# A change to a kernel

A Trainium2 kernel in raw Bass. Each change is traced through the code before it is run; then its result is given, and at the end why.

## The inputs

From the reference program:

~~~python
D_MODEL = 1024
BATCH = 1
SEQ = 512
DEPTH = 1
DEC_BATCH = 8
DEC_SEQ = 1
PAST_LEN = 2048
PAGE_SIZE = 128
HEAD_DIM = D_MODEL // 16
NSA_HEADS = 8
NSA_KV_HEADS = 2
NSA_GROUP = NSA_HEADS // NSA_KV_HEADS
MLSTM_HEADS = 4
POOL_GROUPS = 4
NSA_W = NSA_HEADS * HEAD_DIM
KV_W = NSA_KV_HEADS * HEAD_DIM
MLSTM_W = MLSTM_HEADS * HEAD_DIM
POOL_W = POOL_GROUPS * HEAD_DIM
MIX_W = NSA_W + MLSTM_W + POOL_W
IN_SPLITS = (NSA_W, 6 * KV_W, 3 * NSA_HEADS, 3 * MLSTM_W, 2 * MLSTM_HEADS, MLSTM_W, POOL_W)
IN_W = NSA_W + 6 * KV_W + 3 * NSA_HEADS + 3 * MLSTM_W + 2 * MLSTM_HEADS + MLSTM_W + POOL_W
CMP_STRIDE = 16
CMP_LEN = 2 * CMP_STRIDE
SLC_BLOCK = 64
SLC_RATIO = SLC_BLOCK // CMP_STRIDE
N_SEL = 16
WINDOW = 512
Q_BLOCK = 128
MLSTM_CHUNK = 64
POOL_WINDOWS = (2, 4, 8, 16)
POOL_STATE = 15
D_FF = 2816
FFN_CONV = 3
RMS_EPS = 1e-6
NEG = -1e30
FORCE = 1e6
kernel_name = 'hybrid_nsa_mlstm_pool_decoder_step'
~~~

The reference program's inputs, by name, type and shape:

~~~text
x_prompt: float32 [1, 512, 1024]
x_sample: float32 [8, 1, 1024]
cache_k: float32 [1, 160, 128, 2, 2, 64]
cache_v: float32 [1, 160, 128, 2, 2, 64]
cache_win_k: float32 [1, 8, 512, 2, 64]
cache_win_v: float32 [1, 8, 512, 2, 64]
state_mlstm_C: float32 [1, 8, 4, 64, 64]
state_mlstm_n: float32 [1, 8, 4, 64]
state_mlstm_m: float32 [1, 8, 4]
state_pool: float32 [1, 8, 15, 256]
state_ffn_conv: float32 [1, 8, 2, 5632]
page_table: int32 [8, 16]
c_prompt: float32 [1, 1024]
c_sample: float32 [8, 1024]
norm1_g: float32 [1, 1024]
norm2_g: float32 [1, 1024]
ada_w: float32 [1, 1024, 6144]
ada_b: float32 [1, 6144]
w_in: float32 [1, 1024, 2592]
nsa_cmp_pos: float32 [1, 2, 32, 64]
nsa_cmp_w: float32 [1, 2, 64, 64]
nsa_cmp_b: float32 [1, 2, 64]
mlstm_gate_b: float32 [1, 8]
pool_w: float32 [1, 4, 64, 64]
pool_scale: float32 [1, 256]
w_out: float32 [1, 1024, 1024]
ffn_w_up: float32 [1, 1024, 5632]
ffn_conv_w: float32 [1, 3, 5632]
ffn_conv_b: float32 [1, 5632]
ffn_w_down: float32 [1, 2816, 1024]
final_g: float32 [1024]
~~~

## The kernel

This version passes the check below. Parts that the changes do not touch are left out, as marked.

~~~python
from contextlib import ExitStack
import numpy as np
import concourse.bass as bass
from concourse import mybir
F32 = mybir.dt.float32
F32R = mybir.dt.float32r
I32 = mybir.dt.int32
ALU = mybir.AluOpType
ACT = mybir.ActivationFunctionType
AX = mybir.AxisListType.X
P = 128
D = 1024
KD = D // P
S = 512
NB = 8
T = S + NB
# ... lines 17 to 19 left out
NH = 8
PAGE = 128
NPG = 16
NPHYS = 160
HALF = NPG // 2
NCB = 127
NCP = S // 16 - 1
# ... lines 27 to 30 left out
SCALE = HD ** -0.5
# ... lines 32 to 43 left out
def _layout(parts):
    at, out = 0, {}
# ... lines 46 to 49 left out
PAR, NPAR = _layout([("g1", 8), ("g2", 8), ("gf", 8), ("ada_b", 48), ("conv_w", 132), ("conv_b", 44), ("pool_s", 2),
                     ("wpos", 64), ("bk", 1), ("gate_b", 1), ("igb", 1), ("fgb", 1), ("c", 72),
                     ("cw", 256), ("bv", 128), ("pw", 256), ("mn", 64), ("mm", 1)])
CON, NCON = _layout([("ident", 128), ("ones", 128), ("mean", 128), ("cq", 128), ("ct", 128), ("cadd", 124), ("cmul", 124),
# ... lines 54 to 67 left out
ITEMS = PART1 + PART2 + LATE
# ... lines 69 to 73 left out
def places():
    out = []
    for g in range(NSLOT):
        turn = (g - N_A) % (RAW + EXTRA)
        if g < EARLY:
            out.append(("early", g))
        elif g >= NMAIN:
            out.append(("early", g - NMAIN))
        elif N_A <= g < len(PART1) and turn >= RAW:
            out.append(("extra", turn - RAW))
        elif N_A <= g < len(PART1):
            out.append(("raw", (N_A + turn) % RAW))
        else:
            out.append(("raw", g % RAW))
    return out
TOKEN_ITEMS = [n for n, (kind, t, _) in enumerate(PART1) if kind == "in" and t >= N_FM]
PLACE = places()
BEFORE = [max((o for o in range(g) if PLACE[o] == PLACE[g]), default=None) for g in range(NSLOT)]
def events(first, last):
    soft = {9: "slc_exp", 18: "flip"}
    out, pend = [], []
    for n in range(first, last):
        kind, t, _ = PART1[n]
        out.append(("lin", n))
        out += pend
# ... lines 99 to 110 stand in the diff
            out += pend
            pend = []
    return out + pend
EVENTS_A, EVENTS_B = events(0, N_A), events(N_A, len(PART1))
def trunk_kernel(nc, xT, wst, par_d, con_d, hot_d, ltri_d, pt_d, cacheA, cacheV, winK, winV, mC, mst, plst, ffst,
                 o_y, o_fm, o_vn, o_st, o_snv, o_wk, o_wv, o_C, o_m, o_pool, o_sC, o_sn, o_sm, o_spool, o_ffp, o_ffs):
    with ExitStack() as ctx:
        def sb(name, shape, dt=F32):
            return ctx.enter_context(nc.sbuf_tensor(name, shape, dt))
        def sem(name):
            return ctx.enter_context(nc.semaphore(name))
        base = -(-nc.sbuf_base // 32) * 32
        arena = sb("arena", [P, 30210])
        def at(name, col, shape, dt=F32):
            return nc.alloc_sbuf_tensor_at(name, shape, dt, offset=base + 4 * col)
        mix = arena[:, 0:4160].rearrange("p (k n) -> p k n", k=KD)
        hR = at("hR", 4160, [P, 2, KD, T], F32R)
        fR = at("fR", 12480, [P, 2, FH, T], F32R)
        big = arena[:, 12480:27464]
        pT = big[:, 0:17 * T].rearrange("p (t n) -> p t n", t=17)
        pages = big[:, 17 * T:17 * T + 2 * HALF * 384].rearrange("p (s j n) -> p s j n", s=2, j=HALF)
        early = [v[:, g * D:(g + 1) * D] for v in (big, arena[:, 4160:12480]) for g in range(EARLY // 2)]
        extra = [arena[:, 4160 + at:4160 + at + D] for at in (1024, 2048, 6144)]
# ... lines 134 to 150 left out
        qs = sb("qs", [P, NB, NH])
        sall_all = sb("sall", [P, NPG * P + NB])
        sall = sall_all[0:64, :]
        scm = sb("scm", [64, P])
        vc = sb("vc", [P, NB, P])
        ptt = sb("ptt", [1, NB * NPG], I32)
        def lay(at, parts):
            out = []
            for n in parts:
# ... lines 160 to 166 stand in the diff
        sn, gN, cout, smr, cst = lay(27464, [1152, 96, 260, 214, 1024])
        gN = gN.rearrange("p (i n) -> p i n", i=ST)
        cout = cout.rearrange("p (h n) -> p h n", h=4)
        tmpv = cst
        KEEP = 4160
        ctmp, kN, wj, dt_, wk, hN, r36, mro, hot = lay(KEEP, [1024, 1024, 1280, 1024, 256, 1024, 512, 512, HOT])
        mrow = arena[:, KEEP + 7168:KEEP + 8192].rearrange("p (a n) -> p a n", a=2)
        kN = kN.rearrange("p (t i n) -> p t i n", t=2, i=ST)
        dt_ = dt_.rearrange("p (a n) -> p a n", a=2)
        wj = (wj, arena[:, 0:1280])
        wk = [v.rearrange("p (j n) -> p j n", j=ST) for v in (wk, arena[:, 1280:1536])]
        hN = hN.rearrange("p (i n) -> p i n", i=ST)
        lfo, zro, bro = sq[:, 0, 0:S], sq[:, 1, 0:S], rstd[:, 0:S]
        pr, prT = lay(KEEP, [2048, 2048])
        md, pc = arena[:, KEEP + 5120:KEEP + 6144], arena[:, KEEP + 7168:KEEP + 7168 + 32 * NCP]
        mds = arena[:, KEEP + 8192:KEEP + 8208]
# ... lines 183 to 187 left out
        zp = (arena[:, KEEP + 3072:KEEP + 3072 + 15 + S], arena[:, 1400:1400 + 15 + S])
        swin, ptS = lay(12480 + 17 * T + NB * S, [520, (NPG + ST + 3) * 64])
        rank, simp, sel = lay(0, [NSB * NSB, 136, 4 * 34])
# ... lines 191 to 195 left out
        yab, sil, ffst_t = lay(0, [2 * T, T, 704])
        ffo_s, ffo_p, zb = lay(23920, [704, 88, 2 * (T + 2)])
# ... lines 198 to 202 left out
        lateT = arena[:, 2264:2264 + D]
        kct = sb("kct", [P, P])
        pcT = sb("pcT", [P, 2, P])
        vcp = sb("vcp", [P, P])
        pooled = sb("pooled", [P, 2, P])
# ... lines 208 to 215 left out
        zsum = sb("zsum", [P, 2, NB])
        mout = sb("mout", [4, 2])
        mv = sb("mv", [P, 32])
        qc = sb("qc", [P, 16])
# ... lines 220 to 225 stand in the diff
        ssx = sb("ssx", [64, 16])
        ps = ctx.enter_context(nc.psum_tensor("ps", [P, 8, 512], F32))
        def con_(name, a=0, b=None, rows=P):
            at, n = CON[name]
            return con[0:rows, at + a:at + (n if b is None else b)]
        def par_(name, a=0, b=None, lo=0, hi=P):
            at, n = PAR[name]
            return par[lo:hi, at + a:at + (n if b is None else b)]
        ident = con_("ident")
# ... lines 235 to 249 left out
        cache_landed = [sem(f"cache_landed{i}") for i in range(2)]
        vcache_landed = [sem(f"vcache_landed{i}") for i in range(2)]
        win_landed, vwin_landed = sem("win_landed"), [sem(f"vwin_landed{i}") for i in range(2)]
        vmul_ready, vmul_used = sem("vmul_ready"), sem("vmul_used")
# ... lines 254 to 260 left out
        silu_exp, silu_ready = sem("silu_exp"), sem("silu_ready")
        xn_ready, h_sample = sem("xn_ready"), sem("h_sample")
        evac_act, evac_dve = sem("evac_act"), sem("evac_dve")
        qs_ready = sem("qs_ready")
# ... lines 265 to 271 stand in the diff
                                                        sem("rt_evac"))
        act_step = sem("act_step")
        bc_evac = sem("bc_evac")
# ... lines 275 to 302 left out
        def raw_slot(g):
            kind, i = PLACE[g]
            return raw[:, i] if kind == "raw" else (early if kind == "early" else extra)[i].rearrange("p (k n) -> p k n", k=KD)
        def landed(g):
            kind, i = PLACE[g]
# ... lines 308 to 310 left out
        def raw_wait(eng, g):
            kind, i = PLACE[g]
# ... lines 313 to 321 left out
        OFF = [0, 512, 896, 1152]
        block = ctx.enter_context(nc.Block())
        @block.sync
        def _(sp):
# ... lines 326 to 336 left out
            def load_half(i):
                b, s = i // 2, i % 2
                if i >= 2:
                    sp.wait_ge(comp_done, i - 1)
                    sp.wait_ge(slc_scored, i - 1)
                for j, pg in enumerate(page_numbers(i)):
                    sp.dma_start(pages[:, s, j, :], cacheA[bass.ds(pg, 1), :, :].rearrange("a p n -> (a p) n"))\
                      .then_inc(cache_landed[s], 16)
# ... lines 345 to 356 left out
            sp.wait_ge(comp_done, 2 * NB)
# ... lines 358 to 448 left out
        def _(pool):
            G = nc.gpsimd
            pool.dma_start(ptt[:, :], pt_d).then_inc(table_landed, 16)
            nc.gpsimd.memset(qs[:, :, :], 0.0).then_inc(memset_done, 1)
            nc.gpsimd.memset(vm[:, :, :, HD:HD + 1], 1.0).then_inc(memset_done, 1)
# ... lines 454 to 466 stand in the diff
                ins.then_inc(pool_step, 1)
                pool.wait_ge(pool_step, chain[0])
            def pool_heads():
# ... lines 470 to 512 left out
        def _(pe):
            mm = nc.tensor.matmul
            def norm_sum(k):
                pe.wait_ge(sq_ready, k + 1)
                mm(ps[:, 4, 0:TH], con_("mean"), sq[:, k % 2, 0:TH], start=(k == 0), stop=(k == KD - 1))
                mm(ps[:, 5, 0:TH], con_("mean"), sq[:, k % 2, TH:T], start=(k == 0), stop=(k == KD - 1)).then_inc(sq_used, 1)
            def norm_total(n):
                pe.wait_ge(sum_ready, n * (KD - 1))
                mm(ps[:, 4, 0:TH], con_("mean"), rstd[:, 0:TH], start=True, stop=True)
                mm(ps[:, 5, 0:TH], con_("mean"), rstd[:, TH:T], start=True, stop=True).then_inc(total_done, 1)
            PASSES = [(0, 0), (0, 1), (1, 0)]
            def product(n):
                kind, t, chunks = ITEMS[n]
                a = 2 * (n % 2)
                if kind == "ada":
                    raw_wait(pe, n)
                    for k in range(KD):
                        last = mm(ps[strips[k % 4], a, 0:P], sc[:, k, :], raw_slot(n)[:, k, :], start=(k < 4), stop=(k >= 4))
                    last.then_inc(slot_done, 1)
                    return
                for j in range(chunks):
# ... lines 534 to 537 left out
                    if (kind, t) in (("in", 0), ("out", 0), ("up", 0)):
                        v = ("in", "out", "up").index(kind)
                        pe.wait_ge(h_hi, v * KD + j + 1)
                        pe.wait_ge(h_lo, v * KD + j + 1)
                    if kind in ("down0", "down1") and t == 0:
                        pe.wait_ge(f_lo, FH * (kind == "down1") + j + 1)
                    src = fR if kind[:4] == "down" else hR
                    for q, (wp, hp) in enumerate(PASSES):
                        for half in range(2):
                            last = mm(ps[:, a + half, 0:TH], wR[:, i % 2, wp, k, :], src[:, hp, j, half * TH:(half + 1) * TH],
                                      start=(j == 0 and q == 0), stop=(j == chunks - 1 and q == 2))
                    if k == KD - 1:
                        last.then_inc(slot_done, 1)
                    elif j == chunks - 1:
# ... lines 552 to 557 stand in the diff
            count = {"slc": 0, "turn": 0}
            def step(ev):
                if ev[0] == "lin":
                    n = ev[1]
# ... lines 562 to 571 left out
                elif ev[0] == "turn":
                    n = ev[1]
# ... lines 574 to 576 left out
                    mm(ps[:, 2 * (n % 2) + 1, 0:9], turned(n, count["turn"]), fold[:, 0:9], start=True, stop=True).then_inc(turn_done, 1)
                    count["turn"] += 1
                elif ev[0] == "tokens":
                    n = ev[1]
                    pe.wait_ge(evac_act, n + 1)
                    v = sq[:, n % 2, :]
                    for i in range(ST):
                        nc.tensor.transpose(ps[:, 2 * (n % 2), i * P:(i + 1) * P], v[:, i * P:(i + 1) * P], ident)
                    nc.tensor.transpose(ps[0:NB, 2 * (n % 2) + 1, 0:P], v[:, S:T], ident).then_inc(tokens_done, 1)
                elif ev[0] == "slc":
                    _, b, s = ev
                    pe.wait_ge(cache_landed[s], 16 * HALF * (b + 1))
                    pe.wait_ge(qs_ready, 1)
# ... lines 590 to 599 stand in the diff
                    for c in range(NPG):
                        nc.tensor.transpose(ps[:, 4 + c // 8, (c % 8) * 64:(c % 8 + 1) * 64], sall[:, c * P:(c + 1) * P],
                                            ident[0:64, 0:64])
                    for c in range(ST):
                        nc.tensor.transpose(ps[:, 6, c * 64:(c + 1) * 64], swin[0:64, c * P:(c + 1) * P], ident[0:64, 0:64])
                    nc.tensor.transpose(ps[0:NCB, 7, 0:64], scm[:, 0:NCB], ident[0:64, 0:64])
                    nc.tensor.transpose(ps[0:NB, 7, 64:128], sall[:, NPG * P:NPG * P + NB], ident[0:64, 0:64])
                    nc.tensor.transpose(ps[0:NB, 7, 128:192], swin[0:64, S:S + NB], ident[0:64, 0:64]).then_inc(spT_done, 1)
                elif ev[0] == "blocks":
                    b = ev[1]
# ... lines 610 to 624 stand in the diff
            pe.wait_ge(tokens_evac, len(TOKEN_ITEMS))
            pe.wait_ge(turn_evac, 16)
            pe.wait_ge(blocks_evac, NB)
            pe.wait_ge(cmp_evac, NB)
            pe.wait_ge(slc_evac, NE)
            for t in range(2):
                for i in range(ST):
                    last = nc.tensor.transpose(ps[:, 4 + t, i * P:(i + 1) * P], pT[:, T_MK + t, i * P:(i + 1) * P], ident)
            last.then_inc(kn_T, 1)
            for c, t in enumerate([T_MQ, T_MQ + 1, T_MK, T_MK + 1, T_G]):
                last = nc.tensor.transpose(ps[0:NB, c // 4, (c % 4) * P:(c % 4 + 1) * P], sT[:, t, :], ident)
            last.then_inc(sn_T, 1)
            for i in range(ST):
                last = nc.tensor.transpose(ps[:, 3, i * P:(i + 1) * P], pT[:, T_G, i * P:(i + 1) * P], ident)
            last.then_inc(g_T, 1)
            pe.wait_ge(pooled_ready, NB + 1)
            mm(ps[:, 6, 0:NCP], par_("cw", 0, P), pooled[:, 0, 0:NCP], start=True, stop=True)
            mm(ps[0:NCP, 6, P:2 * P], pooled[:, 1, 0:NCP], par_("cw", P, 2 * P), start=True, stop=False)
            mm(ps[0:NCP, 6, P:2 * P], con_("ones", 0, NCP, 1), par_("bv", hi=1), start=False, stop=True).then_inc(blocks_done, 1)
            def window_scores(q):
# ... lines 645 to 648 left out
                for j in range(4):
                    last = mm(ps[strips[j], 2, :], qs[:, 4 * q:4 * q + 4, :], kwin[:, 4 * q + j, :], start=True, stop=True)
                last.then_inc(wsc_done, 1)
            pe.wait_ge(sn_evac, 1)
            pe.wait_ge(blocks_evac, NB + 1)
            for c in range(4 * ST):
# ... lines 655 to 657 left out
                at = (c % 8) * 2 * NCP
                last = mm(ps[:, r // 2, at:at + 2 * NCP], pT[:, r, i * P:(i + 1) * P], kct[:, 64:64 + 2 * NCP],
# ... lines 660 to 663 left out
            for i in range(ST):
                last = nc.tensor.transpose(ps[:, 5, i * 36:(i + 1) * 36], r36[0:36, i * P:(i + 1) * P], ident[0:36, 0:36])
# ... lines 666 to 668 left out
            pe.wait_ge(blocks_evac, NB + 1)
            pe.wait_ge(hot_landed, 16)
            mm(ps[0:64, 6, 384:384 + NB], qs[:, :, :], sT[:, T_KS, :], start=True, stop=True)
            mm(ps[0:64, 6, 384 + NB:384 + 2 * NB], qs[:, :, :], sT[:, T_KW, :], start=True, stop=True).then_inc(snew_done, 1)
# ... lines 673 to 678 stand in the diff
                    pe.wait_ge(w_done, 4 * hh + 4)
                    if hh:
                        pe.wait_ge(num_evac, hh)
                for i in ((0, 1), (2,), (3,), ())[part]:
                    for j in range(i + 1):
                        at = OFF[j] + (i - j) * P
                        mm(ps[:, 6, i * 65:i * 65 + 65], wj[hh % 2][:, at:at + P], vm[:, j, hh, :], start=(j == 0), stop=(j == i))
                if part == 3:
                    for j in range(ST):
                        last = mm(ps[0:HD, 3, hh * 65:hh * 65 + 65], wk[hh % 2][:, j, :], vm[:, j, hh, :], start=(j == 0),
# ... lines 689 to 692 left out
            for q in range(21):
                if q < 16:
# ... lines 695 to 698 left out
                    mm(ps[:, 4 + q % 2, 0:S - j * P], pT[rows, T_MK + t, j * P:(j + 1) * P], pT[rows, T_MQ + t, j * P:S],
# ... lines 700 to 702 left out
                if q == 14:
                    pe.wait_ge(imp_in, 1)
                    pe.wait_ge(bc_evac, 4)
                    mm(ps[0:64, 7, 0:NCB], con_("grp", rows=64), scm[:, 0:NCB], start=True, stop=True).then_inc(imp_done, 1)
# ... lines 707 to 733 left out
            def flip(u):
# ... lines 735 to 745 left out
                nc.tensor.transpose(ps[0:NCP, 6, 0:P], pc[:, u, 0:NCP], ident).then_inc(t_done, 1)
            def values(u):
# ... lines 748 to 760 left out
                mm(out, vcp[0:NCP, rows], pcT[0:NCP, u % 2, :], start=False, stop=True).then_inc(pv_done, 1)
# ... lines 762 to 808 left out
        def _(act):
            A = nc.scalar.activation
            chain = [0]
            def link(ins):
                chain[0] += 1
                ins.then_inc(act_step, 1)
                act.wait_ge(act_step, chain[0])
# ... lines 816 to 823 left out
            def hi(i):
# ... lines 825 to 828 left out
                A(wR[:, i % 2, 0, :, :], raw[:, g % RAW, :, :], ACT.Identity).then_inc(hi_ready, 1)
            def normed(n, shift):
                act.wait_ge(h_sample, n + 1)
                A(hR[:, 0, :, S:T], sc2[:, :, 0:NB], ACT.Identity).then_inc(hs_hi, 1)
                for k in range(KD):
                    act.wait_ge(xn_ready, n * KD + k + 1)
# ... lines 835 to 840 stand in the diff
            act.wait_ge(var_ready, 1)
            A(rstd[:, :], rstd[:, :], ACT.Sqrt).then_inc(root_ready, 1)
            count = {"slc": 0, "ada": 0, "turn": 0}
            def step(ev):
                if ev[0] == "turn":
                    act.wait_ge(turn_done, count["turn"] + 1)
                    t = PART1[ev[1]][1]
                    A(mod[:, t, :], ps[:, 2 * (ev[1] % 2) + 1, 0:9], ACT.Identity, bias=par_("ada_b", t, t + 1)).then_inc(turn_evac, 1)
# ... lines 849 to 854 left out
                if ev[0] == "lin":
                    n = ev[1]
                    kind, t, _ = PART1[n]
                    if kind == "in" and n < SPLIT[-1] and SPLIT.index(n) + 1 < N_IN:
                        hi(SPLIT.index(n) + 1)
                    item_ready(act, n)
                    if kind == "ada":
# ... lines 862 to 865 left out
                        A(turned(n, count["ada"]), ps[:, 2 * (n % 2), 0:P], ACT.Identity).then_inc(evac_act, 1)
# ... lines 867 to 870 left out
                    if t < N_FM:
                        A(sT[:, t, :], two[:, 1, TH - NB:TH], ACT.Identity, scale=scale)
                        A(pT[:, t, :].rearrange("p (a n) -> p a n", a=2), two, ACT.Identity, scale=scale).then_inc(evac_act, 1)
                    else:
                        if TOKEN_ITEMS.index(n) >= 2:
                            act.wait_ge(tokens_done, TOKEN_ITEMS.index(n) - 1)
                        A(sq[:, n % 2, :].rearrange("p (a n) -> p a n", a=2), two, ACT.Identity).then_inc(evac_act, 1)
                    if t == 3:
                        act.wait_ge(evac_act, n + 1)
                        act.wait_ge(memset_done, 2)
                        for hh in range(NH):
                            rows = hr[hh // G]
                            last = A(qs[rows, :, hh], sT[rows, hh % G, :], ACT.Identity)
                        last.then_inc(qs_ready, 1)
                elif ev[0] == "tokens":
                    n = ev[1]
# ... lines 887 to 889 left out
                    A(sn[0:NB, c * P:(c + 1) * P], ps[0:NB, 2 * (n % 2) + 1, 0:P], ACT.Identity)
                    one = ps[:, 2 * (n % 2), :]
                    if t < T_MV:
                        A(vn[:, :, (t - T_VS) * P:(t - T_VS + 1) * P], one.rearrange("p (i n) -> p i n", i=ST),
                          ACT.Identity).then_inc(tokens_evac, 1)
                    else:
                        if t == T_MV:
                            act.wait_ge(memset_done, 2)
                        v = one.rearrange("p (i a d) -> p i a d", i=ST, a=2)
                        A(vm[:, :, 2 * (t - T_MV):2 * (t - T_MV) + 2, 0:HD], v, ACT.Identity).then_inc(tokens_evac, 1)
                elif ev[0] == "slc":
# ... lines 901 to 931 stand in the diff
            last.then_inc(kn_evac, 1)
            act.wait_ge(sn_T, 1)
            A(sn[0:NB, 0:512], ps[0:NB, 0, :], ACT.Identity)
            last = A(sn[0:NB, 6 * P:7 * P], ps[0:NB, 1, 0:P], ACT.Identity)
# ... lines 936 to 938 left out
            act.wait_ge(blocks_done, NB + 1)
            for g in range(2):
                A(kct[hr[g], 64 + g * NCP:64 + (g + 1) * NCP], ps[hr[g], 6, 0:NCP], ACT.Identity, bias=par_("bk", lo=hr[g].start, hi=hr[g].stop))
            A(vcp[0:NCP, :], ps[0:NCP, 6, P:2 * P], ACT.Identity).then_inc(blocks_evac, 1)
            act.wait_ge(az_ready, 1)
            link(A(lfo[0:4, :], lfo[0:4, :], ACT.Exp, scale=-1.0))
            A(lfo[0:4, :], lfo[0:4, :], ACT.Ln, bias=1.0).then_inc(ln_ready, 1)
            for q in range(2):
                act.wait_ge(wsc_done, q + 1)
                A(sst[:, q * S:(q + 1) * S], ps[:, 2, :], ACT.Identity).then_inc(wsc_evac, 1)
                act.wait_ge(wsc_evac, q + 1)
                for j in range(4):
                    b = 4 * q + j
                    act.dma_start(swin[8 * b:8 * b + 8, 0:S], sst[40 * j:40 * j + 8, q * S:(q + 1) * S]).then_inc(w_moved[j], 16)
            act.wait_ge(r_T, 1)
            r4 = ps[:, 5, 0:ST * 36].rearrange("p (i n) -> p i n", i=ST)
            A(rT[:, :, :], r4, ACT.Identity)
            A(enm[:, :, :], r4[:, :, 32:36], ACT.Exp, scale=-1.0).then_inc(rt_evac, 1)
            act.wait_ge(rt_evac, 1)
            for q in range(16):
# ... lines 959 to 961 left out
                for head in ([0] if q == 0 else [hh + 1] if j == 2 and hh < 3 else []):
                    act.wait_ge(bc_done, head + 1)
                    A(mrow[:, head % 2, :], ps[:, 7, :], ACT.Identity).then_inc(bc_evac, 1)
# ... lines 965 to 970 left out
                if q == 11:
# ... lines 972 to 974 left out
                    A(scm[:, 0:NCB], scm[:, 0:NCB], ACT.Exp, bias=ssx[:, 1:2], scale=SCALE, accum_out=ssx[:, 2:3]).then_inc(sx_out, 1)
                if q == 13:
                    act.wait_ge(sx_in, 2)
                    A(swin[0:64, 0:T], swin[0:64, 0:T], ACT.Exp, bias=ssx[:, 4:5], scale=SCALE, accum_out=ssx[:, 5:6]).then_inc(sx_out, 1)
                if q == 14:
                    act.wait_ge(saz_ready, 1)
                    link(A(mv[:, 4:5], mv[:, 4:5], ACT.Exp, scale=-1.0))
                    A(mv[:, 4:5], mv[:, 4:5], ACT.Ln, bias=1.0).then_inc(sln_ready, 1)
# ... lines 983 to 997 left out
            for u in range(NU + 1):
                if u < NU:
# ... lines 1000 to 1003 left out
                    for r in range(2):
                        last = A(pr[:, u % 2, r, 0:(i + 1) * P], ps[:, 2 * (u % 2) + r, 0:(i + 1) * P], ACT.Exp,
                                 bias=nmx[:, u % 2, r:r + 1], scale=SCALE, accum_out=sm[:, u % 2, r:r + 1])
                    last.then_inc(p_exp, 1)
                if u >= 1:
# ... lines 1009 to 1013 left out
                    A(prT[:, v % 2, 0, 0:n], ps[:, 4, 0:n], ACT.Identity).then_inc(pt_act, 1)
            N2 = len(PART1)
            for k in range(KD):
                if k == 0:
                    act.wait_ge(mix_ready, 1)
                A(hR[:, 0, k, :], mix[:, k, :], ACT.Identity).then_inc(h_hi, 1)
            nhi = N_IN + 2
            for m, (kind, t, _) in enumerate(PART2):
# ... lines 1022 to 1030 left out
                if kind == "out":
                    act.wait_ge(x_ready, t + 1)
                    squares(1, t)
                    if t == KD - 1:
# ... lines 1035 to 1038 left out
                        A(lateT.rearrange("p (a n) -> p a n", a=2), ps[:, 6:8, :], ACT.Identity).then_inc(late_evac, 1)
                elif kind == "up":
# ... lines 1041 to 1048 left out
                    A(yab[:, b, :], zb[:, b, 2:T + 2], ACT.Identity, bias=par_("conv_b", t, t + 1),
                      scale=par_("conv_w", 3 * t + 2, 3 * t + 3)).then_inc(y_ready, 1)
# ... lines 1051 to 1055 left out
                    else:
# ... lines 1057 to 1059 left out
                        A(fR[:, 0, j % FH, :], yab[:, 1, :], ACT.Identity).then_inc(f_hi, 1)
# ... lines 1061 to 1066 left out
        def _(dve):
            V = nc.vector
            chain = [0]
            def link(ins):
                chain[0] += 1
                ins.then_inc(dve_step, 1)
                dve.wait_ge(dve_step, chain[0])
# ... lines 1074 to 1085 left out
            def normed(n, gain, scale, shift):
                link(V.scalar_tensor_tensor(ab[:, :, :], mod[:, scale:scale + KD, :], 1.0,
                                            par_(gain).unsqueeze(2).broadcast_to([P, KD, 9]), ALU.add, ALU.mult))
                link(V.tensor_tensor(sc2[:, :, 0:NB], x[:, :, S:T], rstd[:, S:T].unsqueeze(1).broadcast_to([P, KD, NB]), ALU.mult))
                link(V.tensor_tensor(sc2[:, :, 0:NB], sc2[:, :, 0:NB], ab[:, :, 1:9], ALU.mult))
                V.tensor_tensor(sc2[:, :, 0:NB], sc2[:, :, 0:NB], mod[:, shift:shift + KD, 1:9], ALU.add).then_inc(h_sample, 1)
                for k in range(KD + 1):
# ... lines 1093 to 1098 left out
                    else:
                        dve.wait_ge(h_hi, n * 2 * KD + k)
                        V.scalar_tensor_tensor(hR[:, 1, k - 1, 0:S], sq[:, (k - 1) % 2, 0:S], mod[:, shift + k - 1, 0:1],
                                               hR[:, 0, k - 1, 0:S].bitcast(F32), ALU.add, ALU.subtract)\
                            .then_inc(h_lo, 1)
# ... lines 1104 to 1120 stand in the diff
                        w = par_("wpos", 32 * kv + 16 * half, 32 * kv + 16 * half + 16).unsqueeze(1).broadcast_to([P, S // 16, 16])
                        o = tmp[:, 0:S].rearrange("p (n j) -> p n j", j=16)
# ... lines 1123 to 1145 stand in the diff
            dve.wait_ge(blocks_done, NB)
            dve.wait_ge(cmp_evac, NB)
            link(V.memset(kct[:, 64:64 + 2 * NCP], 0.0))
            V.tensor_tensor(pooled[:, :, 0:NCP], poolA[:, :, 0:NCP], poolB[:, :, 1:NCP + 1], ALU.add).then_inc(pooled_ready, 1)
            dve.wait_ge(pooled_ready, NB + 1)
# ... lines 1151 to 1153 left out
            link(V.tensor_scalar(r36[0:4, :], pT[0:4, T_G, 0:S], par_("gate_b", hi=4), None, ALU.add))
            link(V.tensor_scalar(bro[0:4, :], pT[32:36, T_G, 0:S], par_("gate_b", lo=32, hi=36), None, ALU.add))
# ... lines 1156 to 1171 left out
            def head_result(hh):
# ... lines 1173 to 1178 left out
                V.tensor_tensor(hN[:, :, hh * HD:(hh + 1) * HD], num[:, :, 0:HD], d4[:, 4:8].unsqueeze(2).broadcast_to([P, ST, HD]),
                                ALU.mult).then_inc(num_evac, 1)
                dve.wait_ge(num_evac, hh + 1)
            def samples_cmp_max():
                link(V.tensor_reduce(ssx[:, 0:1], scm[:, 0:NCB], AX, ALU.max))
                V.tensor_scalar(ssx[:, 1:2], ssx[:, 0:1], -SCALE, None, ALU.mult).then_inc(sx_in, 1)
            def samples_cmp_weights():
# ... lines 1186 to 1189 left out
                link(V.reciprocal(ssx[:, 9:10], ssx[:, 2:3]))
                V.tensor_scalar(scm[:, 0:NCB], scm[:, 0:NCB], ssx[:, 9:10], None, ALU.mult).then_inc(imp_in, 1)
                windows_moved(dve)
                link(V.memset(swin[0:64, 0:1], NEG))
# ... lines 1194 to 1200 stand in the diff
            def samples_gates():
                dve.wait_ge(rows_moved, 16 * 48)
                dve.wait_ge(rec_landed, 32)
                link(V.tensor_tensor(mv[:, 0:1], smr[:, 144:145], par_("igb"), ALU.add))
                link(V.tensor_tensor(mv[:, 1:2], smr[:, 145:146], par_("fgb"), ALU.add))
                V.scalar_tensor_tensor(mv[:, 4:5], mv[:, 1:2], -1.0, mv[:, 1:2], ALU.mult, ALU.max).then_inc(saz_ready, 1)
            def samples_decay():
                dve.wait_ge(sln_ready, 1)
                link(V.scalar_tensor_tensor(mv[:, 1:2], mv[:, 1:2], 0.0, mv[:, 4:5], ALU.min, ALU.subtract))
                link(V.tensor_tensor(mv[:, 2:3], mv[:, 1:2], par_("mm"), ALU.add))
# ... lines 1211 to 1285 left out
            V.tensor_scalar(ssx[:, 7:8], ssx[:, 6:7], -SCALE, None, ALU.mult).then_inc(sx_in, 1)
# ... lines 1287 to 1391 left out
            def residual(m, gate, done):
                kind, t, _ = PART2[m]
# ... lines 1394 to 1407 left out
            for m, (kind, t, _) in enumerate(PART2):
# ... lines 1409 to 1421 left out
                elif kind == "up":
# ... lines 1423 to 1433 left out
                    if b == 0:
                        last.then_inc(silu_in, 1)
                        dve.wait_ge(silu_out, j + 1)
                        dve.sem_inc(y_used, 1)
                    else:
# ... lines 1439 to 1443 left out
                        dve.sem_inc(y_used, 1)
# ... lines 1445 to 1457 left out
def _constants():
    c = np.zeros((P, NCON), np.float32)
    def put(name, a, rows=P):
        at, n = CON[name]
# ... lines 1462 to 1494 left out
def _params(w):
    p = np.zeros((P, NPAR), np.float32)
    def put(name, a, rows=slice(0, P)):
        at, n = PAR[name]
# ... lines 1499 to 1507 left out
    wpos = np.asarray(w["nsa_cmp_pos"])[0].transpose(2, 0, 1)
# ... lines 1509 to 1519 left out
    cw = np.zeros((P, 2, P), np.float32)
# ... lines 1521 to 1529 left out
    put("mm", np.tile(np.asarray(w["state_mlstm_m"])[0].T.reshape(32, 1), (4, 1)))
# ... lines 1531 to 1593 left out
~~~

## The check

Each version is built for the chip and then run in the instruction-level simulator with its race detector on. The run must end, and the outputs must be finite and agree with the reference within bounds. A version can fail by a data race, a semaphore race, a deadlock, NaN or inf, wrong values, a read of memory that it has not written, or a refusal by the build. The simulator fills memory that was never written with NaN and refuses most reads of bytes that still belong to an earlier tile. The race detector takes semaphore waits and drains, with what follows from them, as order. Queue order serves between TensorE's matmuls and transposes, except in the row-tile case below; on another engine it does not order a compute instruction's write after an earlier compute instruction's read, whatever the distance. It also counts as data races, when nothing orders them, two engines on one PSUM bank and 32-partition quadrant, reads included; two matmuls from different row tiles of one tiling mode into one bank and quadrant; and two Pool instructions in which different Q7 cores both read or both write the same 16 partitions, the cores being counted from each operand's start partition. A wait on an engine's compute instruction covers its earlier compute instructions. Most reads of SBUF or PSUM bytes last written under another tensor's name are refused, padding included.

## Change 1, to the kernel above

~~~diff
--- before.py
+++ after.py
@@ -99,12 +99,17 @@
         pend = [("turn", n)] if kind == "ada" else []
         if n - N_A in soft:
             out.append(("soft", soft[n - N_A]))
+        if (kind, t) == ("in", 3):
+            pend.append(("q",))
         if kind == "in" and 4 <= t < 4 + 2 * NB:
             b = (t - 4) // 2
             out.append(("slc", b, t % 2))
             if t % 2:
-                out.append(("blocks", b))
                 pend.append(("cmp", b))
+                if b:
+                    out.append(("blocks", b - 1))
+            if (b, t % 2) == (NB - 1, 1):
+                pend.append(("blocks", b))
         if kind == "in" and t >= N_FM:
             pend.append(("tokens", n))
         if n == 15:
@@ -160,7 +165,9 @@
                 out.append(arena[:, at:at + n])
                 at += n
             return out
-        tmp, poolA, poolB, sst, modn = lay(0, [1024, 256, 256, 2176, 256])
+        qw, poolA, poolB, scs, modn, sst = lay(0, [17 * P - 112, P, P, 2 * P, 256, 1024])
+        tmp = qw[:, 0:S]
+        scs = scs.rearrange("p (a n) -> p a n", a=2)
         poolA = poolA.rearrange("p (k n) -> p k n", k=2)
         poolB = poolB.rearrange("p (k n) -> p k n", k=2)
         modn = modn.rearrange("p (a n) -> p a n", a=2)
@@ -220,6 +227,7 @@
         shh = sb("shh", [P, 16])
         hs8 = sall_all[64:64 + NB, 0:4 * HD]
         fold = sb("fold", [P, 32])
+        place = arena[:, 28712:28896]
         strips = [slice(32 * j, 32 * j + 32) for j in range(4)]
         emos = sb("emos", [P, 2, NB])
         sg = sb("sg", [64, 4])
@@ -265,7 +273,9 @@
         slc_scored, slc_evac = sem("slc_scored"), sem("slc_evac")
         comp_done, pooled_ready = sem("comp_done"), sem("pooled_ready")
         blocks_done, blocks_evac = sem("blocks_done"), sem("blocks_evac")
-        cmp_scored, cmp_evac, sst_moved = sem("cmp_scored"), sem("cmp_evac"), sem("sst_moved")
+        cmp_scored, cmp_evac, sst_moved = sem("cmp_scored"), sem("cmp_evac"), [sem(f"sst_moved{i}") for i in range(2)]
+        cwT_done, cwT_evac, wq_done, qw_ready, scm_ready = (sem("cwT_done"), sem("cwT_evac"), sem("wq_done"), sem("qw_ready"),
+                                                            sem("scm_ready"))
         kn_T, sn_T, g_T, kn_evac, sn_evac, g_exp = (sem("kn_T"), sem("sn_T"), sem("g_T"), sem("kn_evac"),
                                                     sem("sn_evac"), sem("g_exp"))
         az_ready, ln_ready, rows_ready, r_T, rt_evac = (sem("az_ready"), sem("ln_ready"), sem("rows_ready"), sem("r_T"),
@@ -454,13 +464,12 @@
             def value_products(h):
                 b, s = h // 2, h % 2
                 pool.wait_ge(cache_landed[s], 16 * HALF * (b + 1))
-                for w in range(2):
-                    if h or w:
-                        pool.wait_ge(vmul_used, 2 * h + w)
-                    nc.gpsimd.tensor_tensor(tmpv.rearrange("p (a n j) -> p a n j", a=HALF, j=16),
-                                            pages[:, s, :, 2 * P:3 * P].rearrange("p a (n j) -> p a n j", j=16),
-                                            par_("wpos", 32 + 16 * w, 48 + 16 * w).unsqueeze(1).unsqueeze(1).broadcast_to([P, HALF, 8, 16]),
-                                            ALU.mult).then_inc(vmul_ready, 1)
+                if h:
+                    pool.wait_ge(vmul_used, h)
+                nc.gpsimd.tensor_tensor(tmpv.rearrange("p (a n j) -> p a n j", a=HALF, j=16),
+                                        pages[:, s, :, 2 * P:3 * P].rearrange("p a (n j) -> p a n j", j=16),
+                                        par_("wpos", 32, 48).unsqueeze(1).unsqueeze(1).broadcast_to([P, HALF, 8, 16]),
+                                        ALU.mult).then_inc(vmul_ready, 1)
             chain = [0]
             def link(ins):
                 chain[0] += 1
@@ -552,6 +561,7 @@
                         last.then_inc(item_done, 1)
             pe.wait_ge(con_landed, 16)
             pe.wait_ge(par_landed, 16)
+            nc.tensor.transpose(ps[:, 6, 0:P], par_("cw", 0, P), ident).then_inc(cwT_done, 1)
             for k in range(KD):
                 norm_sum(k)
             pe.wait_ge(silu_ready, 1)
@@ -590,10 +600,22 @@
                     if count["slc"]:
                         pe.wait_ge(slc_evac, count["slc"])
                     count["slc"] += 1
-                    for j in range(2):
-                        last = mm(ps[0:NH, 6 + j, :].rearrange("p (j n) -> p j n", j=4), qs[:, b, :],
-                                  pages[:, s, 4 * j:4 * j + 4, P:2 * P], start=True, stop=True)
+                    for j in range(4):
+                        mm(ps[strips[j], 6, s * 256:s * 256 + 256].rearrange("p (a n) -> p a n", a=2), qs[:, b // 4 * 4:b // 4 * 4 + 4, :],
+                           pages[:, s, 2 * j:2 * j + 2, P:2 * P], start=True, stop=True)
+                    pe.wait_ge(qw_ready, 1)
+                    if b:
+                        pe.wait_ge(cmp_evac, b)
+                    for j in range(16):
+                        at = b % 2 * P + s * 64
+                        last = mm(ps[strips[j % 4], 4, at:at + 64].rearrange("p (a n) -> p a n", a=HALF),
+                                  qw[:, j * P + b * 16:j * P + b * 16 + 32], pages[:, s, :, j:P:16], start=(j < 4), stop=(j >= 12))
                     last.then_inc(slc_scored, 1)
+                elif ev == ("q",):
+                    pe.wait_ge(qs_ready, 1)
+                    pe.wait_ge(cwT_evac, 1)
+                    mm(ps[:, 4, 256:256 + 64], kct[:, 0:P], qs[:, :, :], start=True, stop=True)
+                    mm(ps[0:64, 4, 320:321], qs[:, :, :], par_("bk"), start=True, stop=True).then_inc(wq_done, 1)
                 elif ev == ("soft", "flip"):
                     pe.wait_ge(mmix_ready, 1)
                     pe.wait_ge(sp_ready, 1)
@@ -610,15 +632,15 @@
                     pe.wait_ge(pooled_ready, b + 1)
                     if b:
                         pe.wait_ge(blocks_evac, b)
-                        pe.wait_ge(cmp_evac, b)
-                    mm(ps[:, 4, 0:NCB], par_("cw", 0, P), pooled[:, 0, 0:NCB], start=True, stop=True)
-                    mm(ps[0:NCB, 5, 0:P], pooled[:, 1, 0:NCB], par_("cw", P, 2 * P), start=True, stop=False)
+                    mm(ps[0:NCB, 5, 0:P], pooled[:, b % 2, 0:NCB], par_("cw", P, 2 * P), start=True, stop=False)
                     mm(ps[0:NCB, 5, 0:P], con_("ones", 0, NCB, 1), par_("bv", hi=1), start=False, stop=True)\
                         .then_inc(blocks_done, 1)
                 elif ev[0] == "cmp":
                     b = ev[1]
-                    pe.wait_ge(blocks_evac, b + 1)
-                    mm(ps[0:NH, 4, 0:NCB], qs[:, b, :], kct[:, 0:NCB], start=True, stop=True).then_inc(cmp_scored, 1)
+                    pe.wait_ge(cmp_evac, b + 1)
+                    mm(ps[0:64, 7, 0:NCB], place[:, 56 - 8 * b:120 - 8 * b], scs[:, b % 2, 0:NCB], start=(b == 0), stop=False)
+                    mm(ps[0:64, 7, 0:NCB], place[:, 120 - 8 * b:184 - 8 * b], scs[:, b % 2, 1:NCB + 1], start=False, stop=(b == NB - 1))\
+                        .then_inc(cmp_scored, 1)
             for ev in EVENTS_A:
                 step(ev)
             pe.wait_ge(evac_act, N_A)
@@ -673,6 +695,8 @@
             def row_broadcast(hh):
                 if hh:
                     pe.wait_ge(bc_evac, hh)
+                else:
+                    pe.wait_ge(scm_ready, 1)
                 mm(ps[:, 7, :], hot[0:4, hh * P:(hh + 1) * P], mro[0:4, :], start=True, stop=True).then_inc(bc_done, 1)
             def head_sums(hh, part):
                 if part == 0:
@@ -835,6 +859,8 @@
                     A(hR[:, 0, k, 0:S], sq[:, k % 2, 0:S], ACT.Identity, bias=mod[:, shift + k, 0:1]).then_inc(h_hi, 1)
             act.wait_ge(par_landed, 16)
             A(sc2[:, :, :], par_("c").rearrange("p (k n) -> p k n", k=KD), ACT.Exp, scale=-1.0).then_inc(silu_exp, 1)
+            act.wait_ge(cwT_done, 1)
+            A(kct[:, 0:P], ps[:, 6, 0:P], ACT.Identity).then_inc(cwT_evac, 1)
             for k in range(KD):
                 act.wait_ge(x_landed, 16 * KD)
                 squares(0, k)
@@ -901,31 +927,33 @@
                     _, b, s = ev
                     count["slc"] += 1
                     act.wait_ge(slc_scored, count["slc"])
-                    if b and s == 0:
-                        act.wait_ge(sst_moved, 32 * b)
-                    for j in range(2):
-                        at = (2 * s + j) * 512
-                        last = A(sst[0:NH, at:at + 512], ps[0:NH, 6 + j, :], ACT.Identity)
-                    last.then_inc(slc_evac, 1)
+                    if b >= 2 and s == 0:
+                        act.wait_ge(sst_moved[b % 2], 64 * (b // 2))
+                    at = b % 2 * S + s * 256
+                    A(sst[:, at:at + 256], ps[:, 6, s * 256:s * 256 + 256], ACT.Identity).then_inc(slc_evac, 1)
+                    if s:
+                        if b >= 2:
+                            act.wait_ge(cmp_scored, b - 1)
+                        A(scs[:, b % 2, :], ps[:, 4, b % 2 * P:b % 2 * P + P], ACT.Identity).then_inc(cmp_evac, 1)
+                        act.wait_ge(slc_evac, 2 * b + 2)
+                        for j in range(4):
+                            r = 32 * j + b % 4 * 8
+                            act.dma_start(sall[8 * b:8 * b + 8, 0:2048].rearrange("p (s j n) -> p s j n", s=2, j=4)[:, :, j, :],
+                                          sst[r:r + 8, b % 2 * S:b % 2 * S + S].rearrange("p (s n) -> p s n", s=2)).then_inc(sst_moved[b % 2], 16)
                 elif ev[0] == "blocks":
                     act.wait_ge(blocks_done, ev[1] + 1)
-                    A(kct[:, 0:NCB], ps[:, 4, 0:NCB], ACT.Identity, bias=par_("bk"))
                     A(vc[0:NCB, ev[1], :], ps[0:NCB, 5, 0:P], ACT.Identity).then_inc(blocks_evac, 1)
-                elif ev[0] == "cmp":
-                    b = ev[1]
-                    act.wait_ge(cmp_scored, b + 1)
-                    A(sst[0:NH, 2048:2048 + NCB], ps[0:NH, 4, 0:NCB], ACT.Identity).then_inc(cmp_evac, 1)
-                    act.wait_ge(cmp_evac, b + 1)
-                    act.wait_ge(slc_evac, 2 * b + 2)
-                    act.dma_start(sall[8 * b:8 * b + 8, 0:2048], sst[0:NH, 0:2048]).then_inc(sst_moved, 16)
-                    act.dma_start(scm[8 * b:8 * b + 8, 0:NCB], sst[0:NH, 2048:2048 + NCB]).then_inc(sst_moved, 16)
+                elif ev == ("cmp", NB - 1):
+                    act.wait_ge(cmp_scored, NB)
+                    A(scm[:, 0:NCB], ps[0:64, 7, 0:NCB], ACT.Identity, bias=ssx[:, 14:15]).then_inc(scm_ready, 1)
                 elif ev == ("soft", "slc_exp"):
                     act.wait_ge(sx_in, 3)
                     A(sall[:, :], sall[:, :], ACT.Exp, bias=ssx[:, 7:8], scale=SCALE, accum_out=ssx[:, 8:9]).then_inc(sx_out, 1)
             for ev in EVENTS_A:
                 step(ev)
             act.wait_ge(kn_T, 1)
-            act.wait_ge(sst_moved, 32 * NB)
+            for moved in sst_moved:
+                act.wait_ge(moved, 64 * NB // 2)
             act.wait_ge(pooled_ready, NB + 1)
             for t in range(2):
                 last = A(kN[:, t, :, :], ps[:, 4 + t, :].rearrange("p (i n) -> p i n", i=ST), ACT.Identity)
@@ -1104,17 +1132,25 @@
                         dve.wait_ge(h_lo, n * 2 * KD + k)
             def half_sums(h):
                 b, s = h // 2, h % 2
-                dve.wait_ge(cache_landed[s], 16 * HALF * (b + 1))
-                for w, dst in enumerate((poolA, poolB)):
-                    ww = par_("wpos", 16 * w, 16 * w + 16).unsqueeze(1).unsqueeze(1).broadcast_to([P, HALF, 8, 16])
-                    link(V.tensor_tensor(tmp.rearrange("p (a n j) -> p a n j", a=HALF, j=16),
-                                         pages[:, s, :, 0:P].rearrange("p a (n j) -> p a n j", j=16), ww, ALU.mult))
-                    link(V.tensor_reduce(dst[:, 0, 64 * s:64 * s + 64], tmp.rearrange("p (n j) -> p n j", j=16), AX, ALU.add))
-                    dve.wait_ge(vmul_ready, 2 * h + w + 1)
-                    V.tensor_reduce(dst[:, 1, 64 * s:64 * s + 64], tmpv.rearrange("p (n j) -> p n j", j=16), AX, ALU.add)\
-                        .then_inc(vmul_used, 1)
-                dve.wait_ge(vmul_used, 2 * h + 2)
-                dve.sem_inc(comp_done, 1)
+                dve.wait_ge(vmul_ready, h + 1)
+                V.tensor_reduce(poolA.rearrange("p k n -> p (k n)")[:, 64 * s:64 * s + 64], tmpv.rearrange("p (n j) -> p n j", j=16),
+                                AX, ALU.add).then_inc(vmul_used, 1)
+                v = pages[:, s, :, 2 * P:3 * P].rearrange("p a (n j) -> p a n j", j=16)
+                link(V.tensor_tensor(v, v, par_("wpos", 48, 64).unsqueeze(1).unsqueeze(1).broadcast_to([P, HALF, 8, 16]), ALU.mult))
+                V.tensor_reduce(poolB.rearrange("p k n -> p (k n)")[:, 64 * s:64 * s + 64].rearrange("p (a n) -> p a n", a=HALF), v,
+                                AX, ALU.add).then_inc(comp_done, 1)
+                dve.wait_ge(comp_done, h + 1)
+                dve.wait_ge(vmul_used, h + 1)
+            def sample_query():
+                dve.wait_ge(wq_done, 1)
+                wq = ps[:, 4, 256:320].rearrange("p (b h) -> p b h", b=NB).unsqueeze(1).broadcast_to([P, 16, NB, NH])
+                q4 = qw[:, 0:16 * P].rearrange("p (j b w h) -> p j b w h", j=16, b=NB, w=2)
+                V.memset(qw[:, 16 * P:16 * P + 16], 0.0)
+                V.tensor_copy(ssx[:, 14:15], ps[0:64, 4, 320:321])
+                for w in range(2):
+                    c = par_("wpos", 16 * w, 16 * w + 16).unsqueeze(2).unsqueeze(2).broadcast_to([P, 16, NB, NH])
+                    last = V.tensor_tensor(q4[:, :, :, w, :], wq, c, ALU.mult)
+                last.then_inc(qw_ready, 1)
             def prompt_sums():
                 for kv, src in enumerate((pT[:, T_KC, 0:S], pT[:, T_VC, 0:S])):
                     for half, dst in enumerate((poolA, poolB)):
@@ -1123,23 +1159,28 @@
                         link(V.tensor_tensor(o, src.rearrange("p (n j) -> p n j", j=16), w, ALU.mult))
                         link(V.tensor_reduce(dst[:, kv, 0:S // 16], o, AX, ALU.add))
             link(V.memset(sc[:, :, :], 0.0))
+            link(V.memset(place[:, :], 0.0))
             dve.wait_ge(silu_exp, 1)
             link(V.tensor_scalar(sc2[:, :, :], sc2[:, :, :], 1.0, None, ALU.add))
             link(V.reciprocal(sc2[:, :, :], sc2[:, :, :]))
             dve.wait_ge(con_landed, 16)
-            V.tensor_reduce(fold[:, :], ident.rearrange("p (j c) -> p c j", j=4), AX, ALU.add)
+            link(V.tensor_reduce(fold[:, :], ident.rearrange("p (j c) -> p c j", j=4), AX, ALU.add))
+            V.tensor_copy(place[:, 56:64], fold[:, 0:8])
+            V.tensor_copy(place[:, 120:128], fold[:, 8:16])
             V.tensor_tensor(sc[:, :, 0:9], sc2[:, :, :], par_("c").rearrange("p (k n) -> p k n", k=KD), ALU.mult).then_inc(silu_ready, 1)
             root(0)
             half_sums(0)
             dve.wait_ge(turn_evac, 16)
             dve.wait_ge(x_landed, 16 * KD)
             normed(0, "g1", 8, 0)
+            sample_query()
             for b in range(NB):
                 for h in range(2 * b + (b == 0), 2 * b + 2):
                     half_sums(h)
-                if b:
-                    dve.wait_ge(blocks_done, b)
-                V.tensor_tensor(pooled[:, :, 0:NCB], poolA[:, :, 0:NCB], poolB[:, :, 1:NCB + 1], ALU.add).then_inc(pooled_ready, 1)
+                if b >= 2:
+                    dve.wait_ge(blocks_done, b - 1)
+                V.tensor_tensor(pooled[:, b % 2, 0:NCB], poolA.rearrange("p k n -> p (k n)")[:, 0:NCB],
+                                poolB.rearrange("p k n -> p (k n)")[:, 1:NCB + 1], ALU.add).then_inc(pooled_ready, 1)
                 dve.wait_ge(pooled_ready, b + 1)
             dve.wait_ge(evac_act, N_A)
             prompt_sums()
@@ -1194,7 +1235,9 @@
                 link(V.tensor_reduce(ssx[:, 3:4], swin[0:64, 0:T], AX, ALU.max))
                 V.tensor_scalar(ssx[:, 4:5], ssx[:, 3:4], -SCALE, None, ALU.mult).then_inc(sx_in, 1)
             dve.wait_ge(snew_done, 1)
-            dve.wait_ge(sst_moved, 32 * NB)
+            for moved in sst_moved:
+                dve.wait_ge(moved, 64 * NB // 2)
+            dve.wait_ge(scm_ready, 1)
             link(V.tensor_tensor(sall[:, NPG * P:NPG * P + NB], ps[0:64, 6, 384:384 + NB], con_("newm", rows=64), ALU.add))
             link(V.tensor_tensor(swin[0:64, S:T], ps[0:64, 6, 384 + NB:384 + 2 * NB], con_("newm", rows=64), ALU.add))
             q_, k_, v_ = smr[:, 0:64], smr[:, 64:128], smr[:, 128:144]
~~~

### Trace

1. The diff, hunk by hunk.
 - `events`: adds `("q",)` after ("in",3). `blocks(b-1)` now follows `slc(b,1)`, and `blocks(7)` is pended.
 - `lay(0, ...)`: qw 0:2064, poolA 2064:2192, poolB 2192:2320, scs 2320:2576, modn 2576:2832, sst 2832:3856.
 - `place` = arena 28712:28896.
 - Semaphores: a pair `sst_moved`, plus five new ones.
 - Pool: one value product per half.
 - PE: cwT into bank 6, slc by strips into bank 6, compressed scores into bank 4, q into bank 4, blocks into bank 5, cmp into bank 7, and a wait in `row_broadcast`.
 - ACT: evacuation into sst/scs, four DMAs per sample, scm.
 - DVE: new `half_sums`, `sample_query`, `place`, two-slot `pooled`, new waits.

2. Event order. `lin` is appended, then the old `pend`. For t=3, `q` is pended and comes out after lin(4), before `slc(0,0)`. With t=5, `slc(0,1)` is appended and `cmp 0` pended. With t=7, `blocks 0` follows `slc(1,1)`. With t=19 come `slc(7,1)` and `blocks 6`, then `cmp 7, blocks 7` later. Each sample gets one of each. ACT has no branch for `("q",)` in its printed lines, and needs none.

3. The algebra of the folded query. The old score is qᵀ(cwᵀ·pooled + bk). The transpose puts cwᵀ in `kct`, and `mm(..., kct[:, 0:P], qs)` gives cw·q. The second matmul gives q·bk as [64,1]. `q4` is (j b w h), so column j*128+b*16+w*8+h. The lhsT of 32 columns holds w0, w1 and 16 columns of the next sample. For j=15, b=7 it ends at 1920+112+32=2064, and `V.memset(qw[:, 16 * P:16 * P + 16], 0.0)` fills the tail. The broadcasts are [P,16,8,8] on each side: legal, with one PSUM input.

4. Is the accumulation over j right? Strip j%4 gets four matmuls: j<4 starts and j>=12 stops. Strips are separate quadrants. The start at s=1 clears the bits of the s=0 columns, not the data, and those groups are finished (the Trainium skill, PSUM page: `first_mm` clears bits over bank × quadrants). All use K=128, so no differing row tiles arise. All 128 rows and both 64-column halves of a slot are written before ACT copies 128 columns.

5. `place`: columns 56:64 pick p%32 = h, and 120:128 pick p%32 = 8+h. Sample 0: window 56:120 gives m=0..7; window 120:184 gives m=0..7, its end equal to the width 184. Sample 3: 32:96 gives m=24..31; 96:160 gives m=24..31. Sample 7: 0:64 gives m=56..63; 64:128 gives m=56..63. No window catches the other group. The second matmul's rhs is shifted by one block, matching poolA[n]+poolB[n+1]. Unused rows are finite and meet zeros. Bank 7 starts once at b=0. The printed A events touch banks 0-6 otherwise, so no start clears its bits. `row_broadcast(0)` waits `scm_ready` before bank 7 is reused.

6. Does `place` collide? The layout from 27464 gives sn to 28616, gN to 28712, cout to 28972, smr to 29186, cst after. It lies in cout, a state output; cout's writers are left out. Pages end at 27464. The memset is linked, fold is linked, and the copies precede `silu_ready`, which PE waits for.

7. Bank 4. `q` waits `qs_ready`, which follows the input products and thus the norm. DVE reads it, then `last.then_inc(qw_ready, 1)`, and PE waits for that before bank 4 scores. ACT reads at s=1 and increments `cmp_evac`; slc(b+1,0) waits `cmp_evac` b+1. No overlap. Bank 6: cwT is read before `cwT_evac`, waited at `q`; each later slc waits all previous `slc_evac`. Bank 5: blocks wait `blocks_evac`.

8. Slots and counts. scs: ACT at b=2 waits `cmp_scored` 1, so cmp 0 has read slot 0. At b=7 it waits 6, so cmp 5 is done. sst: b=2 waits `sst_moved[0]` 64, b=6 waits 192. Four DMAs of 16 over four samples total 256 = 64*8//2. Only one sample is in flight per semaphore, so no earlier wait is met by mixed completions. The rearrangement: strip j holds pages 2j, 2j+1 at row 32j+b%4*8, and the destination column is s*1024+j*256. This matches the old order.
 pooled: b=2 waits `blocks_done` 1, freeing slot 0; b=7 waits 6, freeing slot 1.

9. `half_sums`. Pool's product h waits `vmul_used` h. DVE waits `vmul_ready` h+1, which carries Pool's cache wait, before it overwrites the value columns in place. Could PE read those? It reads 0:P and P:2P only. `comp_done` follows the reduce of the rewritten columns, so SP's reload is ordered. wpos 32:48 and 48:64 are the two value halves. poolA is rewritten only after `pooled_ready`. Whether an unprinted wait uses the old `vmul_used` total cannot be read here; the printed user is right.

10. Deadlock? DVE stops at `wq_done`, having done half 0 and `normed(0)`. PE reaches `q` after lin(4) and needs nothing later from DVE. slc(0,0) needs `qw_ready`, given before half 1. load_half(2) needs `comp_done` 1 and `slc_scored` 1; load_half(3) needs 2 and 2, `comp_done` 2 coming after `sample_query`. Pool's product 1 needs `vmul_used` 1, from half 0. Product 2 already depended on load_half(2), hence on slc(0,0). Middle: slc(3,1) needs half 7, which needs `comp_done` 6, so DVE has passed sample 2's pooled sum, which waits `blocks_done` 1, issued after slc(1,1). At the end, blocks 7 needs half 15 only. No cycle.

11. `prompt_sums` now writes `tmp` = qw[:, 0:512], which PE reads in slc(7,1). Is it ordered? The wait `dve.wait_ge(evac_act, N_A)` needs the last item of A. pT has 17 tiles and four token tiles are implied by sn, so t=20 would follow t=19; slc(7,1) precedes lin(20) on PE, and the evacuation covers it. The list itself is left out. Later DVE writes also have `blocks_done` NB, after cmp 7.

12. Other overlays. zp's second buffer (1400:1927) lay partly on old sst, so its writer had to follow the sst DMAs; that implies slc(7,1) too, covering qw. modn moved from 3712 to 2576: its writers and readers are left out, so a clash with mix chunks 4 and 5 (2080:3120) cannot be tested. `kct` is cleared only after `cmp_evac` NB, long after `q` read it. ssx column 14 reaches ACT through `qw_ready`, PE and `cmp_scored`.

13. Weighing. Every printed access is ordered and the arithmetic equals the old, up to fp32 rounding order. The riskiest new access is the overwrite of qw by `prompt_sums`, closed by `dve.wait_ge(evac_act, N_A)`; next is the moved modn, with a data race or wrong values as the residual risk. The forecast is a pass.

Verdict before the run: it passes the check (chance of passing: 80 in 100).

### Result

The version passed the check. It also gave the right result on a Trainium2 chip.

## Why change 1 passed

A near version failed with a semaphore race:

~~~text
SemaphoreRace: Activation (I-9807) waits for semaphore $173 sst_moved >= 64, which can be met by Activation (I-9771) (incremented it to 16), Activation (I-9772) (incremented it to 32), Activation (I-9773) (incremented it to 48), Activation (I-9774) (incremented it to 64) and also by Activation (I-9793) (incremented it to 80), Activation (I-9794) (incremented it to 96), Activation (I-9795) (incremented it to 112), Activation (I-9796) (incremented it to 128): on hardware the wait may pass after either.
~~~

From that version to this one:

~~~diff
--- before.py
+++ after.py
@@ -274,5 +274,5 @@
         comp_done, pooled_ready = sem("comp_done"), sem("pooled_ready")
         blocks_done, blocks_evac = sem("blocks_done"), sem("blocks_evac")
-        cmp_scored, cmp_evac, sst_moved = sem("cmp_scored"), sem("cmp_evac"), sem("sst_moved")
+        cmp_scored, cmp_evac, sst_moved = sem("cmp_scored"), sem("cmp_evac"), [sem(f"sst_moved{i}") for i in range(2)]
         cwT_done, cwT_evac, wq_done, qw_ready, scm_ready = (sem("cwT_done"), sem("cwT_evac"), sem("wq_done"), sem("qw_ready"),
                                                             sem("scm_ready"))
@@ -929,5 +929,5 @@
                     act.wait_ge(slc_scored, count["slc"])
                     if b >= 2 and s == 0:
-                        act.wait_ge(sst_moved, 64 * (b - 1))
+                        act.wait_ge(sst_moved[b % 2], 64 * (b // 2))
                     at = b % 2 * S + s * 256
                     A(sst[:, at:at + 256], ps[:, 6, s * 256:s * 256 + 256], ACT.Identity).then_inc(slc_evac, 1)
@@ -940,5 +940,5 @@
                             r = 32 * j + b % 4 * 8
                             act.dma_start(sall[8 * b:8 * b + 8, 0:2048].rearrange("p (s j n) -> p s j n", s=2, j=4)[:, :, j, :],
-                                          sst[r:r + 8, b % 2 * S:b % 2 * S + S].rearrange("p (s n) -> p s n", s=2)).then_inc(sst_moved, 16)
+                                          sst[r:r + 8, b % 2 * S:b % 2 * S + S].rearrange("p (s n) -> p s n", s=2)).then_inc(sst_moved[b % 2], 16)
                 elif ev[0] == "blocks":
                     act.wait_ge(blocks_done, ev[1] + 1)
@@ -953,5 +953,6 @@
                 step(ev)
             act.wait_ge(kn_T, 1)
-            act.wait_ge(sst_moved, 64 * NB)
+            for moved in sst_moved:
+                act.wait_ge(moved, 64 * NB // 2)
             act.wait_ge(pooled_ready, NB + 1)
             for t in range(2):
@@ -1235,5 +1236,6 @@
                 V.tensor_scalar(ssx[:, 4:5], ssx[:, 3:4], -SCALE, None, ALU.mult).then_inc(sx_in, 1)
             dve.wait_ge(snew_done, 1)
-            dve.wait_ge(sst_moved, 64 * NB)
+            for moved in sst_moved:
+                dve.wait_ge(moved, 64 * NB // 2)
             dve.wait_ge(scm_ready, 1)
             link(V.tensor_tensor(sall[:, NPG * P:NPG * P + NB], ps[0:64, 6, 384:384 + NB], con_("newm", rows=64), ALU.add))
~~~

The place that could most easily break is the reuse of the two `sst` slots. Sample b fills slot `b % 2`, and four DMAs move it to `sall`. Sample b+2 may overwrite the slot only after those four have landed.

The near version counted every DMA on one `sst_moved` and waited `64 * (b - 1)`. At b=2 that is 64, but the DMAs of samples 0 and 1 had both been issued. The message shows two groups of four, reaching 64 (I-9771 to I-9774) and 128 (I-9793 to I-9796), likely samples 0 and 1. Either group could meet the wait.

Here `act.wait_ge(sst_moved[b % 2], 64 * (b // 2))` and `.then_inc(sst_moved[b % 2], 16)` give each slot its own count. Sample 2 waits for 64 on semaphore 0, where only sample 0 has incremented. Sample 2's own DMAs are issued after that wait, so one sample at most is in flight per semaphore. Each ends at 4·4·16 = 256 = `64 * NB // 2`.

The deciding rule is in the message, and the Trainium skill's page on DMA states it too: two DMAs in flight on one semaphore can fill each other's count, so use one semaphore per in-flight slot. The near version on a chip is not run.

The trace in hindsight. The forecast was right. Step 8 decided it: "Only one sample is in flight per semaphore".

Step 10 is false twice. "needs `comp_done` 6, so DVE has passed sample 2's pooled sum": `comp_done` 6 comes at the end of half 5, before that sum, so only sample 1's sum is past. No cycle follows, since `blocks_done` 1 comes from blocks 0, right after slc(1,1). "blocks 7 needs half 15 only": it also waits for `blocks_evac` 7.

Step 13 ranks qw and modn as riskiest and omits `sst_moved`, where the near version failed.

Step 2's neighbouring items, step 11's item list and step 12's zp and modn users rested on left-out lines. The pass settles the doubts about modn and the unseen `vmul_used` wait for the simulator.

To carry over. When a staging buffer drained by DMAs becomes double-buffered, list the DMAs in flight at each reuse wait; if two slots' DMAs, in flight together, share one semaphore, a partial count does not say which slot landed, so give each slot its own.
